# A change to a kernel

A Trainium2 kernel in raw Bass. Each change is traced through the code before it is run; then its result is given, and at the end why.

## The inputs

From the reference program:

~~~python
D_MODEL = 1024
BATCH = 1
SEQ = 512
DEPTH = 2
MEM_LEN = 256
D_MIX = D_MODEL
GLA_WIDTH = 3 * D_MIX // 8
GLA_HEADS = 4
GLA_DV = GLA_WIDTH // GLA_HEADS
GLA_DK = GLA_DV // 2
GLA_RANK = 16
GLA_TAU = 16.0
GLA_CHUNK = 64
DSA_WIDTH = 3 * D_MIX // 8
DSA_DH = 64
DSA_HEADS = DSA_WIDTH // DSA_DH
IDX_HEADS = 8
IDX_DIM = 64
TOPK_MAX = 256
Q_BLOCK = 128
CONV_CH = D_MIX - GLA_WIDTH - DSA_WIDTH
CONV_WIDTH = 31
NUM_BUCKETS = 32
MAX_DISTANCE = 128
X_HEADS = 4
X_DH = 64
N_GROUPS = 4
EXPERTS_PER_GROUP = 4
N_EXPERTS = N_GROUPS * EXPERTS_PER_GROUP
TOPK_EXPERTS = 2
D_EXPERT = 512
NORM_EPS = 1e-6
IN_SIZES = (GLA_HEADS * GLA_DK, GLA_HEADS * GLA_DK, GLA_WIDTH, GLA_RANK, GLA_WIDTH,
            DSA_WIDTH, DSA_WIDTH, DSA_WIDTH, IDX_HEADS * IDX_DIM, IDX_DIM, IDX_HEADS,
            2 * CONV_CH)
D_IN = sum(IN_SIZES)
kernel_name = "hybrid_gla_dsa_conformer_hmoe"
~~~

The reference program's inputs, by name, type and shape:

~~~text
x: float32 [1, 512, 1024]
mem: float32 [1, 256, 1024]
rel_bias: float32 [32, 6]
norm_mix: float32 [2, 1024]
w_in: float32 [2, 1024, 3416]
gla_wa2: float32 [2, 16, 192]
gla_ba: float32 [2, 192]
gla_onorm: float32 [2, 96]
dsa_qnorm: float32 [2, 64]
dsa_knorm: float32 [2, 64]
conv_w: float32 [2, 31, 256]
conv_b: float32 [2, 256]
conv_ln_g: float32 [2, 256]
conv_ln_b: float32 [2, 256]
w_out: float32 [2, 1024, 1024]
norm_x: float32 [2, 1024]
norm_mem: float32 [2, 1024]
w_cq: float32 [2, 1024, 256]
w_ckv: float32 [2, 1024, 512]
x_qnorm: float32 [2, 64]
x_knorm: float32 [2, 64]
w_co: float32 [2, 256, 1024]
norm_ffn: float32 [2, 1024]
w_rg: float32 [2, 1024, 4]
b_rg: float32 [2, 4]
w_re: float32 [2, 1024, 16]
b_re: float32 [2, 16]
w_gate: float32 [2, 16, 1024, 512]
w_up: float32 [2, 16, 1024, 512]
w_down: float32 [2, 16, 512, 1024]
~~~

## The kernel

This version passes the check below. Parts that the changes do not touch are left out, as marked.

~~~python
from contextlib import ExitStack
import concourse.bass as bass
from concourse import mybir
import numpy as np
F32 = mybir.dt.float32
I32 = mybir.dt.int32
U32 = mybir.dt.uint32
U8 = mybir.dt.uint8
F32R = mybir.dt.float32r
ALU = mybir.AluOpType
ACT = mybir.ActivationFunctionType
AX = mybir.AxisListType.X
P = 128
D, S, L, M = 1024, 512, 2, 256
KD = D // P
NT = S // P
# ... lines 17 to 34 left out
SIZES = dict(gq=GH * GK, gk=GH * GK, gv=GH * GV, lr=RANK, gr=GH * GV, dq=AH * AD, dk=AH * AD, dv=AH * AD,
# ... lines 36 to 40 left out
CHUNKS = [
    [(0, COL["ik"], ID), (ID, COL["lr"], RANK), (ID + RANK, COL["iw"], IH)],
    [(0, COL["iq"], IH * ID)],
    [(0, COL["dq"], AH * AD)],
    [(0, COL["dk"], AH * AD)],
# ... lines 46 to 52 left out
def host_constants():
    p, c = np.arange(P)[:, None], np.arange(P)[None, :]
    ident = (p == c).astype(np.float32)
    same_head = (p // 64 == c // 64).astype(np.float32)
    before = (p < c).astype(np.float32)
# ... lines 58 to 68 left out
    cf = np.concatenate([ident, same_head, before, iota, tok, steps, gated], 1)
# ... lines 70 to 98 left out
def program(nc, A, out):
    ctx = ExitStack()
    with ctx:
        def sb(name, shape, dt=F32):
            return ctx.enter_context(nc.sbuf_tensor(name, shape, dt))
# ... lines 104 to 136 left out
        ident, same_head = cf[:, 0:P], cf[:, P:2 * P]
        before, iota = cf[:, 2 * P:3 * P], cf[:, 3 * P:4 * P]
# ... lines 139 to 143 left out
        psw = ctx.enter_context(nc.psum_tensor("ps", [P, 8 * 512], F32))
        ps = [psw[:, 512 * i:512 * i + 512] for i in range(8)]
# ... lines 146 to 151 left out
        s_const, s_tables, s_line, s_toep, s_ones = (ctx.enter_context(nc.semaphore(n)) for n in (
# ... lines 153 to 162 left out
        sN = {n: sem(n) for n in (
            "proj_done", "proj_out", "dots_done", "heads_in", "rests_in",
            "relu_done", "relu_used", "causal_done", "conv_done", "sq_ready", "sum_done", "sums_root", "normed",
# ... lines 166 to 192 left out
        def engine(eng, own):
            def do(ins, mark=None, wait=True):
                s = sN[mark] if mark else own
                count[s] = count.get(s, 0) + 1
                ins.then_inc(s, 1)
                if wait:
                    eng.wait_ge(s, count[s])
            return do
        def root(do, out, src, n, mark, wait=True):
            do(nc.scalar.activation(out, src, ACT.Sqrt, bias=epst[0:out.shape[0], :], scale=1.0 / n), mark, wait=wait)
        def inverse_roots(act, do, banks, n, summed, mark, rows=P, outs=None):
            for m, bank in enumerate(banks):
                act.wait_ge(sN[summed], m + 1)
                do(nc.scalar.activation(ps[bank][0:rows, :], ps[bank][0:rows, :], ACT.Ln, bias=epst[0:rows, :], scale=1.0 / n))
            for m, bank in enumerate(banks):
                out = outs[m][0:rows, :] if outs else ps[bank][0:rows, :]
                do(nc.scalar.activation(out, ps[bank][0:rows, :], ACT.Exp, scale=-0.5), mark, wait=False)
        place = [-(-nc.sbuf_base // 32) * 32]
        def lay(name, shape, dt=F32):
            t = nc.alloc_sbuf_tensor_at(name, shape, dt, offset=place[0])
            place[0] += 4 * int(np.prod(shape[1:]))
            return t
        slots_at = place[0]
        arena = lay("arena", [P, 6 * SLOT])
        place_of_scratch = place[0]
        scratch = lay("scratch", [P, 7680])
        hT = lay("hT", [P, KD, S])
        place_of_mixg = place[0]
        mixg = lay("mixg", [P, GH, S])
        mixr = lay("mixr", [P, 5, S])
        place_of_sel = place[0]
# ... lines 224 to 229 stand in the diff
        wh = [lay(f"head_{n}", [P, c, w], F32R) for n, c, w in KINDS]
        wl = [lay(f"rest_{n}", [P, c, w], F32R) for n, c, w in KINDS]
        xg = lay("xg", [P, D])
        xh, xl = lay("xg_head", [P, KD, P], F32R), lay("xg_rest", [P, KD, P], F32R)
        he = lay("he", [P, F])
        hh, hl = lay("he_head", [P, F // P, P], F32R), lay("he_rest", [P, F // P, P], F32R)
        yb = lay("yb", [P, D])
        behind = place_of_sel + 4 * (3 * S + KD * LOADED[0])
        hot_rows = nc.alloc_sbuf_tensor_at("hot_rows", [P, NT, P], F32, offset=behind)
        hot = nc.alloc_sbuf_tensor_at("hot", [P, NT, P], F32, offset=behind + 4 * NT * P)
        up = 3 * SLOT
        SPLIT = [2, 3, 4, 5]
        iq_head = nc.alloc_sbuf_tensor_at("iq_head", [P, KD, 512], F32R, offset=place_of_scratch + 4 * 3072)
        hT_head = nc.alloc_sbuf_tensor_at("hT_head", [P, KD, S], F32R, offset=x_at)
        hT_rest = nc.alloc_sbuf_tensor_at("hT_rest", [P, KD, S], F32R, offset=slots_at + 4 * (up + 3072))
        w_head = [nc.alloc_sbuf_tensor_at(f"w_head{i}", [P, KD, 512], F32R, offset=at)
                  for i, at in enumerate((slots_at + 4 * (up + 7168), place_of_mixg))]
        w_rest = [nc.alloc_sbuf_tensor_at(f"w_rest{i}", [P, KD, 512], F32R, offset=slots_at + 4 * SLOT * i) for i in range(NSLOT)]
        ya = [[view(arena, at + D * t, D) for t in range(NT)] for at in (2 * SLOT, up + SLOT)]
        last_raw, last_head, last_rest = (w[:, :, :].rearrange("p (c a) n -> p c (a n)", a=2) for w in (raw[0], wh[0], wl[0]))
        w_first = nc.alloc_sbuf_tensor_at("w_first", [P, KD * LOADED[0]], F32, offset=place_of_sel + 4 * 3 * S)
        rsw = rs[:, :, :].rearrange("p n s -> p (n s)")
        line, onehot = view(rsw, 0, 384, rows=AH), view(rsw, 384, 384, rows=NB)
        def chunk_at(n):
            return view(arena, n % NSLOT * SLOT, KD, 512) if n else view(w_first, 0, KD, LOADED[0])
        def load_chunk(sp, l, n):
            w_in = A["w_in"][l:l + 1].rearrange("o (c p) n -> p (o c) n", p=P)
            for dst, col, width in CHUNKS[n]:
                sp.dma_start(chunk_at(n)[:, :, dst:dst + width], w_in[:, :, col:col + width]).then_inc(s_w[n % NSLOT], 16)
        def gather_rows(gp, k, t):
            gp.indirect_dma_start(out=ya[k][t], out_offset=None, in_=yrows,
# ... lines 261 to 285 left out
        def row_root(act, do, t):
            do(nc.scalar.activation(xg[:, :], x[:, t, :], ACT.Square, accum_out=small[:, t:t + 1]))
            root(do, small[:, 4 + t:5 + t], small[:, t:t + 1], D, "rows_root")
        def row_inverse(dve, do, t, mark=None):
            dve.wait_ge(sN["rows_root"], t + 1)
            do(nc.vector.reciprocal(small[:, 12 + t:13 + t], small[:, 4 + t:5 + t]), mark, wait=mark is None)
        def row_out(dve, do, l, t, q, mark):
            dve.wait_ge(sN["rows_tr"], 2 * t + q + 1)
            at = NPC * l + PC["gmix"] + 4 * q
            do(nc.vector.tensor_tensor(hT[:, 4 * q:4 * q + 4, P * t:P * t + P], ps[4 + q][:, :].rearrange("p (c t) -> p c t", t=P),
                                       vecs[:, at:at + 4].unsqueeze(2).to_broadcast([P, 4, P]), ALU.mult), mark, wait=False)
# ... lines 297 to 308 left out
        for l in range(L):
# ... lines 310 to 316 left out
            wide = [rs[:, 0, :], rs[:, 1, :], sq[:, 0, :], sq[:, 1, :]]
            ik2 = sq[:, 1, :]
# ... lines 319 to 334 left out
            dq, dk = view(scratch, 3072, 3, S), view(scratch, 4608, 3, S)
# ... lines 336 to 361 left out
            def OP_BANK(n):
                return (0, 1, 3)[n % 3]
            JOBS = [(0, 0, ID + RANK + IH, "T", "ik", 0)]
            JOBS += [(1, P * i, P, "T", "iq", i) for i in range(4)]
            JOBS += [(2, P * i, P, "T", "dq", i) for i in range(3)] + [(3, P * i, P, "T", "dk", i) for i in range(3)]
            JOBS += [(4, 0, AH * AD, "tok", "dv", i) for i in range(NT)]
            JOBS += [(5, P * i, P, "T", "gq", i) for i in range(2)] + [(5, 2 * P + P * i, P, "T", "gk", i) for i in range(2)]
            BEFORE_STEPS = len(JOBS)
            JOBS += [(6, P * i, P, "T", "ca", i) for i in range(2)] + [(6, CC + P * i, P, "T", "cg", i) for i in range(2)]
            JOBS += [(7, 0, GH * GV, "tok", "gv", i) for i in range(NT)]
            JOBS += [(None, 0, P, "kt", "kt", i) for i in range(2)]
            JOBS += [(8, 0, P, "T", "gr", 0)] + [(None, 0, P, "upd", "upd", c) for c in range(3)]
            JOBS += [(8, P, P, "T", "gr", 1)] + [(None, 0, GV, "o", "o", h) for h in range(2)]
            JOBS += [(8, 2 * P, P, "T", "gr", 2)] + [(None, 0, GV, "o", "o", h) for h in range(2, GH)]
            NJ = len(JOBS)
            def k_of(chunk):
                return chunk % NSLOT
            def chunks_loaded(chunk):
                return 16 * sum(len(CHUNKS[c]) for c in range(k_of(chunk), chunk + 1, NSLOT))
            def done(name):
                return max(n for n, j in enumerate(JOBS) if j[4] == name) + 1
            DEST = dict(iq=lambda i: iq[:, i, :],
                        ca=lambda i: cin[:, i, CW - 1:], cg=lambda i: csig[:, i, :], dq=lambda i: dq[:, i, :],
                        dk=lambda i: dk[:, i, :], dv=lambda i: dv[:, i, :], gq=lambda i: gq[:, i, :],
                        gk=lambda i: gk[:, i, :], gv=lambda i: gv[:, i, :], gr=lambda i: gr[:, i, :],
                        kt=lambda i: kdecT[:, :, i, :])
            AFTER_IDX = done("iq")
            STEPS = [(i, h) for i in range(NT) for h in range(AH)]
# ... lines 390 to 395 stand in the diff
            parts, pace = [], 0.0
            for n in range(BEFORE_STEPS, NJ):
                for c in range(KD if JOBS[n][0] is not None else 1):
                    parts.append((n, c))
            total = sum(LENGTH[JOBS[n][4]] for n, c in parts)
            work_of, left, spent = [], list(parts), 0.0
            for n in range(NS):
                pace += EARLY_US if n < EARLY else (total - EARLY * EARLY_US) / (LAST_FILLED - EARLY)
                mine = []
                while left and (spent < pace or n == NS - 1) and not (JOBS[left[0][0]][4] == "o" and n < FIRST_O):
                    mine.append(left.pop(0))
                    spent += LENGTH[JOBS[mine[-1][0]][4]]
                work_of.append(mine)
            def ended_in(n):
                return [j for j, c in work_of[n] if c == (KD if JOBS[j][0] is not None else 1) - 1]
            def step_of(job):
                return next(n for n in range(NS) if job in ended_in(n))
            PRODUCTS = [None] + [(v, e) for v in range(NLEV) for e in range(2)]
            NP = len(PRODUCTS)
            FACTORED = step_of(done("cg") - 1) + 1
            STATES = step_of(done("upd") - 1) + 1
            FIRST_TAP, LAST_TAP, MEAN = step_of(done("cg") - 1) + 1, 21, 22
            def taps_of(n):
                a, b = (max(0, min(2 * CW, 2 * CW * (m - FIRST_TAP) // (LAST_TAP + 1 - FIRST_TAP))) for m in (n, n + 1))
                return range(a, b)
            def head_rows(h):
                pieces = [(r, 32, (GV * h + r) // P, (GV * h + r) % P) for r in range(0, GV, 32)]
                return [(0, GV, 0, 0)] if h == 0 else [(0, 64, 1, 64), pieces[2]] if h == 2 else pieces
# ... lines 424 to 426 left out
            def _(sp):
# ... lines 428 to 437 left out
                for n in range(NSLOT, len(CHUNKS)):
                    sp.wait_ge(sN["proj_done"], max(m for m, j in enumerate(JOBS) if j[0] == n - NSLOT) + 1)
                    load_chunk(sp, l, n)
                    if n == NSLOT and l == 0:
                        sp.wait_ge(s_line, 2)
                        sp.dma_start(bline.rearrange("(h j) -> h j", j=384), line).then_inc(s_toep, 16)
                        sp.wait_ge(s_toep, 16)
                        sp.dma_start(skew[0:P * AH * 384].rearrange("(p i) -> p i", p=P),
                                     bass.AP(tensor=bline.tensor, offset=0, ap=[[0, P], [1, AH * 384]])).then_inc(s_toep, 16)
                        sp.wait_ge(s_toep, 32)
                        sp.dma_start(bfar[:, :], A["rel_bias"][NB - 1:NB, :].to_broadcast([P, AH]))\
                          .then_inc(s_toep, 16)
                        sp.dma_start(toep[:, :, :], bass.AP(tensor=skew.tensor, offset=P - 1,
                                                            ap=[[AH * 384 - 1, P], [384, AH], [1, 2 * P]])).then_inc(s_toep, 16)
# ... lines 452 to 462 left out
                sp.wait_ge(sN["proj_done"], done("o"))
                sp.dma_start(view(arena, 0, GC, D), w[:, 0:GC, :]).then_inc(sN["wo_in"], 16)
                sp.dma_start(wo[KD - 1], w[:, KD - 1, :]).then_inc(sN["wo_in"], 16)
                sp.wait_ge(sN["proj_done"], NJ)
                sp.dma_start(mem, A["mem"][0].rearrange("(n p) d -> p n d", p=P)).then_inc(sN["mem_in"], 16)
                sp.wait_ge(sN["pv_done"], NS)
                sp.dma_start(wckv, layer("w_ckv").rearrange("o (c p) n -> p (o c) n", p=P)).then_inc(sN["wckv_in"], 16)
                if l == 0:
                    sp.wait_ge(s_zero, 32)
            @block.tensor
            def _(pe):
                if l == 0:
                    pe.wait_ge(s_const, 16)
                    for t in range(NT):
                        row_turned(pe, t)
                        idle_products(2)
                pe.wait_ge(sN["rows_hT"], NT)
                pe.wait_ge(sN["rows_hA"], NT)
                def split_project(n):
                    chunk, col, width, kind, name, i = JOBS[n]
                    wl = w_rest[k_of(chunk)]
                    if chunk == 1:
                        wh = iq_head
                        pe.wait_ge(sN["heads_in"], 3 + i)
                        if i:
                            pe.wait_ge(sN["rests_in"], i)
                    else:
# ... lines 490 to 496 stand in the diff
                        if kind == "T":
                            o, at = ps[n % 2][0:width, :], slice(col, col + width)
                            pairs = ((wh[:, c, at], hT_head[:, c, :]), (wl[:, c, at], hT_head[:, c, :]), (wh[:, c, at], hT_rest[:, c, :]))
                        else:
                            o, at, tile = ps[n % 2][:, 0:width], slice(col, col + width), slice(P * i, P * i + P)
                            pairs = ((hT_head[:, c, tile], wh[:, c, at]), (hT_head[:, c, tile], wl[:, c, at]), (hT_rest[:, c, tile], wh[:, c, at]))
                        for a, (lhs, rhs) in enumerate(pairs):
                            last = nc.tensor.matmul(o, lhs, rhs, start=(c == 0 and a == 0), stop=(c == KD - 1 and a == 2))
                    last.then_inc(sN["proj_done"], 1)
                def project(n, chunks=range(KD)):
                    chunk, col, width, kind, name, i = JOBS[n]
                    k = chunk % NSLOT
                    first = JOBS.index(next(j for j in JOBS if j[0] == chunk))
                    if n == first and 0 in chunks:
                        pe.wait_ge(s_w[k], 16 * sum(len(CHUNKS[c]) for c in range(k, chunk + 1, NSLOT)))
                    if n >= 2 and 0 in chunks:
                        pe.wait_ge(sN["proj_out"], n - 1)
                    w = chunk_at(chunk)
                    if chunk == 1 or chunk in SPLIT:
                        split_project(n)
                        return
                    for c in chunks:
                        if kind == "T":
                            last = nc.tensor.matmul(ps[n % 2][0:width, :], w[:, c, col:col + width], hT[:, c, :],
                                                    start=(c == 0), stop=(c == KD - 1))
                        else:
                            last = nc.tensor.matmul(ps[n % 2][:, 0:width], hT[:, c, P * i:P * i + P],
# ... lines 524 to 570 left out
                            o = ps[2][:, at:at + 64].rearrange("p (n w) -> p n w", w=HALVES[v])
                            k = lev[v % 2][r, h // 2, P * c:P * c + P]
                            q = k.rearrange("p (n w) -> p n w", w=2 * HALVES[v])[:, :, HALVES[v]:]
                            last = nc.tensor.matmul(o, k, q, start=True, stop=True)
                    last.then_inc(sN["lev_mm"], 1)
                for n in range(done("ik") + 1):
                    project(n)
                if l == 0:
                    pe.wait_ge(s_tables, 64)
                    nc.tensor.matmul(ps[4][0:AH, 0:384], small[0:NB, 56:56 + AH], onehot, start=True, stop=True)\
                      .then_inc(s_line, 1)
                pe.wait_ge(sN["proj_out"], done("ik"))
                for i in range(2):
                    nc.tensor.matmul(ps[6 + i][:, :], wa2[:, i, :], lrT, start=True, stop=True).then_inc(sN["a_done"], 1)
                for i in range(NT):
                    last = nc.tensor.transpose(ps[5][:, (RANK + IH) * i:(RANK + IH) * (i + 1)], lrwT[:, P * i:P * i + P],
                                               ident[0:RANK + IH, 0:RANK + IH])
                last.then_inc(sN["iw_t"], 1)
                for n in range(done("ik") + 1, AFTER_IDX):
                    project(n)
                pe.wait_ge(sN["proj_out"], AFTER_IDX)
                pe.wait_ge(sN["sig_abs"], 2)
                pe.wait_ge(sN["iw_out"], 1)
                for n, (i, h) in enumerate(DOTS):
                    if n >= 4:
                        pe.wait_ge(sN["relu_done"], n - 3)
                    r = pair_rows(h, ID)
                    nc.tensor.matmul(ps[4 + n % 4][:, 0:P * (i + 1)], iq[r, h // 2, P * i:P * i + P],
# ... lines 599 to 605 stand in the diff
                for n in range(6):
                    project(AFTER_IDX + 1 + n)
                    head_sum(n)
                for n in range(AFTER_IDX + 7, BEFORE_STEPS):
                    project(n)
                pe.wait_ge(sN["normed"], 6)
                pe.wait_ge(sN["proj_out"], done("dv"))
                def logits(n):
                    i, h = STEPS[n]
                    r = pair_rows(h, AD)
                    if n >= 2:
                        pe.wait_ge(sN["lg_out"], n - 1)
                    nc.tensor.matmul(ps[4 + n % 2][:, 0:P * (i + 1)], dq[r, h // 2, P * i:P * i + P],
                                     dk[r, h // 2, 0:P * (i + 1)], start=True, stop=True).then_inc(sN["lg_done"], 1)
                def turn(n):
                    i, h = STEPS[n]
                    pe.wait_ge(sN["p_norm"], n + 1)
                    if n >= 2:
                        pe.wait_ge(sN["pt_out"], n - 1)
                    for j in range(i + 1):
                        last = nc.tensor.transpose(ps[6 + n % 2][:, P * j:P * j + P], lg[:, n % 2, P * j:P * j + P], ident)
                    last.then_inc(sN["pt_done"], 1)
                def values(n):
                    i, h = STEPS[n]
                    pe.wait_ge(sN["pt_out"], n + 1)
                    if h == 0 and i:
                        pe.wait_ge(sN["tile_out"], i)
                    for j in range(i + 1):
# ... lines 634 to 687 left out
            def _(act):
                do = engine(act, ca_)
                if l == 0:
                    act.dma_start(cf[:, :], A["cf"]).then_inc(s_const, 16)
# ... lines 692 to 697 left out
                def evacuate(n):
                    chunk, col, width, kind, name, i = JOBS[n]
                    act.wait_ge(sN["proj_done"], n + 1)
                    if kind == "o":
                        for r, rows, c, at in head_rows(i):
                            last = nc.scalar.activation(mixg[at:at + rows, c, :], ps[n % 2][r:r + rows, :], ACT.Copy)
                        last.then_inc(sN["proj_out"], 1)
                        if i:
                            act.wait_ge(sN["proj_out"], n + 1)
                            do(nc.scalar.activation(wide[i - 1], mixg[:, i - 1, :], ACT.Square), "squares", wait=False)
                        return
                    if kind == "upd":
                        act.wait_ge(sN["at_zero"], 2)
                        src = ps[n % 2][:, 0:384].rearrange("p (i d) -> p i d", i=2)
                        for e in range(2):
                            at = (slice(64 * e, 64 * e + GK), slice(0, 2), slice(GV * e, GV * e + GV))
                            last = nc.scalar.activation(st[at[0], i, at[1], at[2]], src[at], ACT.Copy)
# ... lines 715 to 720 left out
                    nc.scalar.activation(DEST[name](i), src, ACT.Copy, scale=scale).then_inc(sN["proj_out"], 1)
# ... lines 722 to 724 left out
                def rows_head():
# ... lines 726 to 729 left out
                    for c in (slice(0, 4), slice(4, KD)):
                        nc.scalar.activation(hT_head[:, c, :], hT[:, c, :], ACT.Copy).then_inc(sN["heads_in"], 1)
                def iq_heads():
                    act.wait_ge(s_w[1], chunks_loaded(1))
                    for i in range(4):
                        at = slice(P * i, P * i + P)
                        nc.scalar.activation(iq_head[:, :, at], chunk_at(1)[:, :, at], ACT.Copy).then_inc(sN["heads_in"], 1)
                def chunk_head(m):
                    chunk, w = SPLIT[m], LOADED[SPLIT[m]]
                    act.wait_ge(s_w[k_of(chunk)], chunks_loaded(chunk))
                    if m == 1:
                        act.wait_ge(sN["dots_done"], len(DOTS))
                    if m >= 2:
                        act.wait_ge(sN["proj_done"], done(("dq", "dk")[m - 2]))
                    nc.scalar.activation(w_head[m % 2][:, :, 0:w], chunk_at(chunk)[:, :, 0:w], ACT.Copy).then_inc(sN["heads_in"], 1)
                rows_head()
                iq_heads()
                act.wait_ge(sN["proj_done"], 1)
                nc.scalar.activation(lrwT, ps[0][ID:ID + RANK + IH, :], ACT.Copy)
                for r in range(0, P, ID):
                    last = nc.scalar.activation(ik2[r:r + ID, :], ps[0][0:ID, :], ACT.Copy)
                last.then_inc(sN["proj_out"], 1)
                evacuate(done("ik"))
                chunk_head(0)
                for i in range(2):
                    act.wait_ge(sN["a_done"], i + 1)
                    act.wait_ge(sN["sig_abs"], i + 4)
                    do(nc.scalar.activation(ld[:, i, :], b[:, i, :], ACT.Abs))
                    do(nc.scalar.activation(ld[:, i, :], ld[:, i, :], ACT.Exp, scale=-1.0))
                    do(nc.scalar.activation(ld[:, i, :], ld[:, i, :], ACT.Ln, bias=ones[:, 0:1]), "sig_ln")
                for n in range(done("ik") + 1, AFTER_IDX):
                    evacuate(n)
                act.wait_ge(sN["b_ready"], 2)
                for n, (i, h) in enumerate(DOTS):
                    act.wait_ge(sN["dots_done"], n + 1)
                    if n >= 4:
                        act.wait_ge(sN["relu_used"], n - 3)
# ... lines 767 to 778 stand in the diff
                evacuate(AFTER_IDX + 6)
                for n in range(6):
                    act.wait_ge(sN["sum_done"], n + 1)
                    e, by = (epsq, float(AD)) if n < 3 else (epst, 1.0)
                    do(nc.scalar.activation(ps[QK_SUMS[n]], ps[QK_SUMS[n]], ACT.Ln, bias=e[:, :], scale=by / AD))
                evacuate(AFTER_IDX + 7)
                for n in range(6):
                    do(nc.scalar.activation(ps[QK_SUMS[n]], ps[QK_SUMS[n]], ACT.Exp, scale=-0.5), "sums_root", wait=False)
                for n in range(AFTER_IDX + 8, BEFORE_STEPS):
                    evacuate(n)
                def exps(n):
                    i, h = STEPS[n]
                    act.wait_ge(sN["lg_out"], n + 1)
                    s = lg[:, n % 2, 0:P * (i + 1)]
                    nc.scalar.activation(s, s, ACT.Exp, bias=small[:, 8 + n % 2:9 + n % 2],
                                         accum_out=small[:, 10 + n % 2:11 + n % 2]).then_inc(sN["exp_done"], 1)
                def turned(n):
                    i, h = STEPS[n]
                    act.wait_ge(sN["pt_done"], n + 1)
                    if n >= 2:
                        act.wait_ge(sN["pv_done"], n - 1)
                    nc.scalar.activation(pT[:, n % 2, 0:P * (i + 1)], ps[6 + n % 2][:, 0:P * (i + 1)], ACT.Copy)\
                      .then_inc(sN["pt_out"], 1)
                def tile_output(i):
                    act.wait_ge(sN["pv_done"], AH * (i + 1))
                    nc.scalar.activation(mixr[:, 0:3, P * i:P * i + P], ps[3][:, 0:3 * P].rearrange("p (c t) -> p c t", t=P),
                                         ACT.Copy).then_inc(sN["tile_out"], 1)
                def level_decays(v):
# ... lines 807 to 810 left out
                    do(nc.scalar.activation(d[:, :, :half], d[:, :, :half], ACT.Exp, scale=-1.0), "lev_e", wait=False)
                exps(0)
                for n in range(NS):
# ... lines 814 to 818 left out
                    if n == FACTORED:
                        act.wait_ge(sN["el_done"], 1)
                        do(nc.scalar.activation(kdec, kdec, ACT.Exp, scale=-1.0), "decays", wait=False)
                        do(nc.scalar.activation(qexp, b, ACT.Exp), "decays", wait=False)
# ... lines 823 to 827 left out
                for i in range(2):
                    act.wait_ge(sN["cen_done"], i + 1)
                    do(nc.scalar.activation(csq[:, i, :], mixr[:, 3 + i, :], ACT.Square), "squares", wait=False)
                tile_output(NT - 1)
                for j in range(GC):
                    act.wait_ge(sN["osum"], j + 1)
                    do(nc.scalar.activation(ps[4 + j], ps[4 + j], ACT.Ln, bias=epst[:, :], scale=1.0 / GV), wait=False)
                act.wait_ge(sN["conv_sums"], 2)
                do(nc.scalar.activation(ps[2], ps[2], ACT.Ln, bias=epst[:, :], scale=1.0 / CC))
                for j in range(GC):
                    do(nc.scalar.activation(wide[j], ps[4 + j], ACT.Exp, scale=-0.5), "roots", wait=False)
                do(nc.scalar.activation(ps[2], ps[2], ACT.Exp, scale=-0.5), "roots", wait=False)
                act.wait_ge(sN["proj_out"], NJ)
                for j in range(GC):
                    do(nc.scalar.activation(gr[:, j, :], gr[:, j, :], ACT.Silu), "gr_ready", wait=False)
                for i in range(2):
                    act.wait_ge(sN["cnorm"], i + 1)
                    do(nc.scalar.activation(mixr[:, 3 + i, :], mixr[:, 3 + i, :], ACT.Silu, scale=pc("clg", i), bias=pc("clb", i)), "gr_ready",
                       wait=False)
            @block.vector
            def _(dve):
                do = engine(dve, cv_)
                if l == 0:
# ... lines 851 to 854 left out
                    dve.wait_ge(s_const, 16)
# ... lines 856 to 866 left out
                def rows_rests(c):
                    do(nc.vector.tensor_tensor(hT_rest[:, c, :], hT[:, c, :], hT_head[:, c, :].bitcast(F32), ALU.subtract), "sig_abs", wait=False)
# ... lines 869 to 871 left out
                do(nc.vector.tensor_tensor(w_rest[1][:, :, 0:P], chunk_at(1)[:, :, 0:P], iq_head[:, :, 0:P].bitcast(F32), ALU.subtract), "sig_abs",
                   wait=False)
# ... lines 874 to 884 left out
                for i in range(2):
                    dve.wait_ge(sN["sig_ln"], i + 1)
                    do(nc.vector.scalar_tensor_tensor(b[:, i, :], b[:, i, :], 0.0, ld[:, i, :], ALU.min, ALU.subtract))
# ... lines 888 to 909 left out
                for n in range(6):
                    t = (dq if n < 3 else dk)[:, n % 3, :]
                    dve.wait_ge(sN["sums_root"], n + 1)
                    do(nc.vector.scalar_tensor_tensor(t, t, pc("dqn" if n < 3 else "dkn"), ps[QK_SUMS[n]][:, :], ALU.mult, ALU.mult),
# ... lines 914 to 941 left out
                def differences(v):
# ... lines 943 to 946 left out
                    do(nc.vector.tensor_tensor(halves(lev[v % 2], half), bv, bv[:, :, half - 1:half].to_broadcast([P, 2 * S // (2 * half), 2 * half]),
                                               ALU.subtract), "lev_d")
# ... lines 949 to 968 left out
                def decay_to_end():
                    dve.wait_ge(sN["proj_out"], done("cg"))
                    bc = halves(b, P // 2)
                    do(nc.vector.tensor_tensor(halves(kdec, P // 2), bc, bc[:, :, P - 1:P].to_broadcast([P, 2 * NT, P]), ALU.subtract), "el_done")
# ... lines 973 to 1002 left out
                    if n == STATES:
                        states()
                    for m in taps_of(n):
                        conv_tap(m)
                    if n == LAST_TAP:
                        do(nc.vector.memset(small[:, 60:61], 0.0), "conv_done")
                dve.wait_ge(sN["conv_sums"], 1)
                for i in range(2):
                    do(nc.vector.scalar_tensor_tensor(mixr[:, 3 + i, :], ps[2], -1.0 / CC, mixr[:, 3 + i, :], ALU.mult, ALU.add), "cen_done")
                for j in range(GC):
                    dve.wait_ge(sN["roots"], j + 1)
                    do(nc.vector.scalar_tensor_tensor(mixg[:, j, :], mixg[:, j, :], pc("onorm", j), wide[j], ALU.mult, ALU.mult))
                dve.wait_ge(sN["roots"], GC + 1)
                for i in range(2):
                    do(nc.vector.tensor_tensor(mixr[:, 3 + i, :], mixr[:, 3 + i, :], ps[2], ALU.mult), "cnorm")
                for j in range(GC):
                    dve.wait_ge(sN["gr_ready"], j + 1)
                    do(nc.vector.tensor_tensor(mixg[:, j, :], mixg[:, j, :], gr[:, j, :], ALU.mult), "odone")
            @block.gpsimd
            def _(gp):
                do = engine(gp, cp_)
                def iq_rest(i):
                    at = slice(P * i, P * i + P)
                    gp.wait_ge(sN["heads_in"], 3 + i)
                    nc.gpsimd.tensor_tensor(w_rest[1][:, :, at], chunk_at(1)[:, :, at], iq_head[:, :, at].bitcast(F32), ALU.subtract)\
                      .then_inc(sN["rests_in"], 1)
                def chunk_rest(m):
                    gp.wait_ge(sN["heads_in"], 7 + m)
# ... lines 1031 to 1036 stand in the diff
                if l == 0:
                    gp.wait_ge(s_toep, 64)
                for i in range(NT):
                    gp.wait_ge(sN["relu_used"], IH * (i + 1))
# ... lines 1041 to 1048 stand in the diff
                    gp.wait_ge(sN["lev_e"], v + 1)
                    d = halves(lev[v % 2], half)[:, :, :half]
                    do(nc.gpsimd.tensor_tensor(d, halves(gk, half)[:, :, :half], d, ALU.mult), "lev_k")
                for n, (i, h) in enumerate(STEPS):
                    if n >= 2:
                        gp.wait_ge(sN["lg_out"], n - 1)
                    if h == 0:
                        gp.wait_ge(sN["sel_done"], i + 1)
                    near = 2 if i else 1
                    w0 = P * (i + 1 - near)
                    if w0:
                        do(nc.gpsimd.tensor_scalar(bm[:, n % 2, 0:w0], sel[:, i, 0:w0], bfar[:, h:h + 1], None, ALU.add))
                    do(nc.gpsimd.tensor_tensor(bm[:, n % 2, w0:P * (i + 1)], sel[:, i, w0:P * (i + 1)],
                                               toep[:, h, 2 * P - P * near:2 * P], ALU.add), "bm_done")
                    if n == 1:
                        gp.wait_ge(sN["proj_out"], done("gk"))
                        do(nc.gpsimd.memset(AT, 0.0), "at_zero")
                        do(nc.gpsimd.tensor_tensor(lev[1], gq, gk, ALU.mult), "lev_k")
                    if n >= 4 and n % 2 == 0 and (n - 4) // 2 < NLEV:
                        level_keys((n - 4) // 2)
                    if n == STATES - 1:
                        gp.wait_ge(sN["proj_done"], done("kt"))
                        do(nc.gpsimd.memset(st, 0.0), "at_zero")
            def part(q, j):
                n = KINDS[q][1] // 2
                return slice(n * j, n * j + n)
            def split(q, j, n):
                return (s_split[q], 2 * n + j) if q < 2 else (s_split[3 - j], n)
# ... lines 1077 to 1094 left out
            def weights_head(act, q, n, before):
                for j in range(2):
# ... lines 1097 to 1099 left out
                    nc.scalar.activation(wh[q][:, part(q, j), :], raw[q][:, part(q, j), :], ACT.Copy).then_inc(s_head[q], 1)
            def weights_rest(dve, q, j, n):
                dve.wait_ge(s_head[q], 2 * n + j)
                c = part(q, j)
                nc.vector.tensor_tensor(wl[q][:, c, :], raw[q][:, c, :], wh[q][:, c, :].bitcast(F32), ALU.subtract).then_inc(s_split[q], 1)
            def rows_head(act, half, n, again=True):
# ... lines 1106 to 1108 left out
                for c in range(4 * half, 4 * half + 4):
                    last = nc.scalar.activation(xh[:, c, :], ps[4 + half][:, P * (c % 4):P * (c % 4) + P], ACT.Copy, scale=pc("gffn", c))
                last.then_inc(sN["blk_xh"], 1)
            def rows_rest(dve, half, n):
                dve.wait_ge(sN["blk_xh"], 2 * n - 1 + half)
                for c in range(4 * half, 4 * half + 4):
                    last = nc.vector.scalar_tensor_tensor(xl[:, c, :], ps[4 + half][:, P * (c % 4):P * (c % 4) + P], pc("gffn", c),
                                                          xh[:, c, :].bitcast(F32), ALU.mult, ALU.subtract)
# ... lines 1117 to 1157 left out
            def _(pe):
# ... lines 1159 to 1195 left out
                def head_sums(n):
                    pe.wait_ge(sN["sq_ready"], NORMS + n + 1)
                    nc.tensor.matmul(ps[X_SUMS[n]], same_head, sq[:, n % 2, :], start=True, stop=True)\
# ... lines 1199 to 1325 left out
            def _(act):
# ... lines 1327 to 1329 left out
                def squares(m, rows, t):
                    do(nc.scalar.activation(xn[:, m % 2, :], rows[:, t, :], ACT.Square, accum_out=small[:, m - MM:m - MM + 1]))
# ... lines 1332 to 1339 left out
                def head_squares(n, src):
# ... lines 1341 to 1343 left out
                    do(nc.scalar.activation(sq[:, n % 2, :], src, ACT.Square), "sq_ready", wait=False)
                for n in range(3):
                    head_squares(n, ps[(4, 2, 3)[n]])
                for n in range(3):
                    act.wait_ge(sN["sum_done"], NORMS + n + 1)
                    do(nc.scalar.activation(wide[n], ps[X_SUMS[n]], ACT.Ln, bias=epst[:, :], scale=1.0 / XD), wait=False)
                lns = count[ca_]
                for n in range(3):
                    act.wait_ge(ca_, lns - 2 + n)
                    do(nc.scalar.activation(wide[n], wide[n], ACT.Exp, scale=-0.5), "sums_root", wait=False)
                act.wait_ge(sN["cp_done"], 4)
                do(nc.scalar.activation(cv, ps[5].rearrange("p (i n) -> p i n", i=2), ACT.Copy), "cp_out", wait=False)
# ... lines 1356 to 1364 left out
                def turned(t):
# ... lines 1366 to 1368 left out
                    do(nc.scalar.activation(cpT[t % 2].rearrange("p j h t -> p (j h t)"), psw[:, 6 * 512:8 * 512], ACT.Copy), "c_pto", wait=False)
                def tile_output(t):
# ... lines 1371 to 1373 left out
                    do(nc.scalar.activation(coT[t % 2], ps[0][:, 2 * P * (t % 2):2 * P * (t % 2) + 2 * P].rearrange("p (c t) -> p c t", t=P),
                                            ACT.Copy), "c_o", wait=False)
                def row_squares(t):
                    act.wait_ge(sN["x_cross"], 2 * t + 2)
                    do(nc.scalar.activation(xnf[t], x[:, t, :], ACT.Square, accum_out=small[:, 44 + t:45 + t]))
                def first_head(j):
                    act.wait_ge(s_raw[0][j], 16)
                    nc.scalar.activation(wh[0][:, part(0, j), :], raw[0][:, part(0, j), :], ACT.Copy).then_inc(s_head[0], 1)
# ... lines 1382 to 1401 left out
                for t in range(NT):
                    do(nc.scalar.activation(xnf[t], x[:, t, :], ACT.Copy, scale=small[:, 52 + t:53 + t]), "f_xn", wait=False)
                act.wait_ge(sN["r_lin"], 1)
                do(nc.scalar.activation(rout[:, :, 24:28], rout[:, :, 24:28], ACT.Exp), "r_exp", wait=False)
# ... lines 1406 to 1410 left out
            def _(dve):
# ... lines 1412 to 1519 left out
                do(V.tensor_tensor(R(24, 28), R(0, 4), spread(R(40, 41), 4), ALU.subtract))
                do(V.tensor_tensor(R(44, 45), R(43, 44), R(42, 43), ALU.subtract), "r_lin")
# ... lines 1522 to 1524 left out
                for t in range(NT):
                    do(V.tensor_scalar(one_first[:, t, :], iota, rout[:, t, 100:101], rout[:, t, 80:81], ALU.is_equal, ALU.mult),
                       "r_one" if t == NT - 1 else None, wait=False)
# ... lines 1528 to 1536 left out
                w = sq[0:1, :, :].rearrange("p a b -> p (a b)")[:, 0:NBC * E].rearrange("p (b e) -> p b e", e=E)
# ... lines 1538 to 1543 left out
                do(V.tensor_tensor(exc, cum, nbk, ALU.subtract))
# ... lines 1545 to 1568 left out
            def _(gp):
                for t in range(NT):
                    gp.wait_ge(s_hr[t], 16)
                gp.wait_ge(sN["slots_done"], 1)
                gp.indirect_dma_start(out=xg[:, :], out_offset=None, in_=hrows,
# ... lines 1574 to 1609 left out
            def _(gp):
                def gather():
                    gp.indirect_dma_start(out=xg[:, :], out_offset=None, in_=hrows,
                                          in_offset=bass.IndirectOffsetOnAxis(ap=idx[:, :], axis=0)).then_inc(s_ga[l], 16)
                def rest(n):
                    gp.wait_ge(s_head[2], 2 * n)
                    c = part(2, 0)
                    nc.gpsimd.tensor_tensor(wl[2][:, c, :], raw[2][:, c, :], wh[2][:, c, :].bitcast(F32), ALU.subtract)\
                      .then_inc(s_split[3], 1)
                def rows(n, copied):
                    gp.wait_ge(sN["x_free"], n - 1)
                    gp.nop(nofuse=True)
                    nc.gpsimd.tensor_copy(idx[:, :], slot_tok[:, bass.ds(n - 1, 1)]).then_inc(sN["idx"], 1)
                    gp.wait_ge(sN["idx"], copied)
                    gp.nop(nofuse=True)
                    gather()
                with gp.Fori(1, last_two_out(gp)) as k:
                    rows(k + 2, k)
                    rest(k)
                last, second_last = block_count(gp), last_two_out(gp)
                rest(second_last)
                gp.wait_ge(s_head[2], 2 * last)
                c = part(2, 0)
                nc.gpsimd.tensor_tensor(last_rest[:, c, :], last_raw[:, c, :], last_head[:, c, :].bitcast(F32), ALU.subtract)\
                  .then_inc(s_split[3], 1)
                gp.wait_ge(s_ys, 16 * last)
                gp.wait_ge(*split(2, 1, second_last))
                gp.wait_ge(s_used[1], last)
                gp.nop(nofuse=True)
                for t in range(NT):
                    gather_rows(gp, LOW, t)
                    gather_rows(gp, HIGH, t)
# ... lines 1642 to 1725 left out
            def _(act):
# ... lines 1727 to 1730 left out
                def h_head(n):
                    act.wait_ge(sN["blk_htr"], n)
                    nc.scalar.activation(hh[:, :, :], ps[6][:, :].rearrange("p (c t) -> p c t", t=P), ACT.Copy)                          .then_inc(sN["blk_hh"], 1)
                def outputs(n):
                    act.wait_ge(s_used[2], n)
                    act.wait_ge(s_ys, 16 * n)
                    nc.scalar.activation(yb[:, 0:512], ps[2][:, :], ACT.Copy).then_inc(sN["y_read"], 1)
# ... lines 1738 to 1740 left out
                def second_half(do, t):
                    act.wait_ge(sN["rows_tr"], 2 * t + 2)
                    at = NPC * (l + 1) + PC["gmix"]
                    for c in range(4, KD):
                        ins = nc.scalar.activation(hT[:, c, P * t:P * t + P], ps[5][:, P * (c - 4):P * (c - 4) + P], ACT.Copy,
                                                   scale=vecs[:, at + c:at + c + 1])
                    do(ins, "rows_hA", wait=False)
# ... lines 1748 to 1754 left out
                nc.scalar.activation(hot[:, :, :], ps[7].rearrange("p (t n) -> p t n", n=P), ACT.Copy).then_inc(sN["hot_in"], 1)
# ... lines 1756 to 1770 left out
                for j in range(2):
                    act.wait_ge(s_raw[0][j], 16 * last + 16)
                    nc.scalar.activation(last_head[:, part(2, j), :], last_raw[:, part(2, j), :], ACT.Copy).then_inc(s_head[2], 1)
# ... lines 1774 to 1779 left out
                for q in range(2):
                    act.wait_ge(s_used[2], last + q)
                    nc.scalar.activation(yb[:, 512 * q:512 * q + 512], ps[2 + q], ACT.Copy).then_inc(sN["y_read"], 1)
                if l + 1 < L:
                    do = engine(act, ca_)
                    for t in range(NT):
# ... lines 1786 to 1789 left out
                        if t < 2:
                            act.wait_ge(sN["rows_inv"], t + 1)
                            do(nc.scalar.activation(xn[:, t % 2, :], x[:, t, :], ACT.Copy, scale=small[:, 12 + t:13 + t]), "rows_xn", wait=False)
                    second_half(do, NT - 1)
            @block.vector
            def _(dve):
                dve.sem_inc(sN["y_read"], 2)
                def h_rest(n):
                    dve.wait_ge(sN["blk_hh"], n)
                    nc.vector.tensor_tensor(hl[:, :, :], ps[6][:, :].rearrange("p (c t) -> p c t", t=P), hh[:, :, :].bitcast(F32),
                                            ALU.subtract).then_inc(sN["blk_hl"], 1)
# ... lines 1801 to 1816 left out
                def gates_made(do):
# ... lines 1818 to 1837 left out
                    do(V.tensor_scalar(R(147, 148), R(141, 142), first_of_last, None, ALU.subtract))
                    do(V.scalar_tensor_tensor(early.unsqueeze(2), R(147, 148), 0.0, gates[:, :, 1:2], ALU.is_lt, ALU.mult))
                    for t in range(NT):
                        do(V.tensor_scalar(hot_rows[:, t, :], iota, rout[:, t, 147:148], None, ALU.is_equal),
                           "hot_one" if t == NT - 1 else None, wait=False)
# ... lines 1843 to 1856 left out
                def scaled(do, t):
# ... lines 1858 to 1860 left out
                    do(nc.vector.tensor_scalar(xn[:, t % 2, :], x[:, t, :], small[:, 12 + t:13 + t], None, ALU.mult), "rows_xn", wait=False)
                def rest_last(c):
                    nc.vector.tensor_tensor(last_rest[:, c, :], last_raw[:, c, :], last_head[:, c, :].bitcast(F32), ALU.subtract)\
# ... lines 1864 to 1907 left out
~~~

## The check

Each version is built for the chip and then run in the instruction-level simulator with its race detector on. The run must end, and the outputs must be finite and agree with the reference within bounds. A version can fail by a data race, a semaphore race, a deadlock, NaN or inf, wrong values, a read of memory that it has not written, or a refusal by the build. The simulator fills memory that was never written with NaN and refuses most reads of bytes that still belong to an earlier tile. The race detector takes semaphore waits and drains, with what follows from them, as order. Queue order serves between TensorE's matmuls and transposes, except in the row-tile case below; on another engine it does not order a compute instruction's write after an earlier compute instruction's read, whatever the distance. It also counts as data races, when nothing orders them, two engines on one PSUM bank and 32-partition quadrant, reads included; two matmuls from different row tiles of one tiling mode into one bank and quadrant; and two Pool instructions in which different Q7 cores both read or both write the same 16 partitions, the cores being counted from each operand's start partition. A wait on an engine's compute instruction covers its earlier compute instructions. Most reads of SBUF or PSUM bytes last written under another tensor's name are refused, padding included.

## Change 1, to the kernel above

~~~diff
--- before.py
+++ after.py
@@ -224,6 +224,10 @@
         sel = lay("sel", [P, NT, S])
         sq = lay("sq", [P, 2, S])
         rs = lay("rs", [P, 2, S])
+        sq_at = place_of_sel + 4 * NT * S
+        sq_head = nc.alloc_sbuf_tensor_at("sq_head", [P, 2, S], F32R, offset=sq_at + 4 * 2 * S)
+        sq_rest = nc.alloc_sbuf_tensor_at("sq_rest", [P, 2, S], F32R, offset=sq_at)
+        same_head_r = nc.alloc_sbuf_tensor_at("same_head_r", [P, P], F32R, offset=place_of_scratch + 4 * 2048)
         KINDS = (("w_gate", KD, F), ("w_up", KD, F), ("w_down", F // P, D))
         place[0] = slots_at + 3 * 4 * SLOT
         raw = [view(arena, i * SLOT, c, w) for i, (_, c, w) in enumerate(KINDS)]
@@ -390,6 +394,7 @@
             NS = len(STEPS)
             DOTS = [(i, h) for i in range(NT) for h in range(IH)]
             QK_SUMS = [2, 3, 4, 5, 6, 7]
+            SQ_R = [6, 7, 8, 10, 11, 12]
             NORMS = len(QK_SUMS)
             LENGTH = dict(ca=0.87, cg=0.87, gr=0.87, gv=0.65, kt=0.6, upd=0.7, o=1.5)
             EARLY, EARLY_US, LAST_FILLED, FIRST_O = 4, 6.5, 22, 18
@@ -490,7 +495,7 @@
                         m = SPLIT.index(chunk)
                         wh = w_head[m % 2]
                         pe.wait_ge(sN["heads_in"], 7 + m)
-                        pe.wait_ge(sN["rests_in"], 4 + m)
+                        pe.wait_ge(sN["rests_in"], (4, 5, 9, 13)[m])
                     for c in range(KD):
                         if name == "iq" and i == 0 and c % 4 == 0:
                             pe.wait_ge(sN["sig_abs"], 3 if c else 2)
@@ -599,7 +604,9 @@
                                      ik2[r, 0:P * (i + 1)], start=True, stop=True).then_inc(sN["dots_done"], 1)
                 def head_sum(n):
                     pe.wait_ge(sN["sq_ready"], n + 1)
-                    nc.tensor.matmul(ps[QK_SUMS[n]][:, :], same_head, sq[:, n % 2, :], start=True, stop=True)\
+                    nc.tensor.matmul(ps[QK_SUMS[n]][:, :], same_head_r[:, :], sq_head[:, n % 2, :], start=True, stop=False)
+                    pe.wait_ge(sN["rests_in"], SQ_R[n])
+                    nc.tensor.matmul(ps[QK_SUMS[n]][:, :], same_head_r[:, :], sq_rest[:, n % 2, :], start=False, stop=True)\
                       .then_inc(sN["sum_done"], 1)
                 project(AFTER_IDX)
                 pe.wait_ge(sN["relu_done"], len(DOTS))
@@ -767,12 +774,15 @@
                     nc.scalar.activation(relu[:, n % 4, 0:P * (i + 1)], ps[4 + n % 4][:, 0:P * (i + 1)], ACT.Relu,
                                          scale=ID ** -0.5).then_inc(sN["relu_done"], 1)
                 chunk_head(1)
+                if l == 0:
+                    act.wait_ge(s_toep, 64)
                 for n in range(6):
                     evacuate(AFTER_IDX + n)
                     act.wait_ge(sN["proj_out"], AFTER_IDX + n + 1)
                     if n >= 2:
                         act.wait_ge(sN["sum_done"], n - 1)
-                    do(nc.scalar.activation(sq[:, n % 2, :], (dq if n < 3 else dk)[:, n % 3, :], ACT.Square), "sq_ready", wait=False)
+                    do(nc.scalar.activation(sq[:, n % 2, :], (dq if n < 3 else dk)[:, n % 3, :], ACT.Square))
+                    do(nc.scalar.activation(sq_head[:, n % 2, :], sq[:, n % 2, :], ACT.Copy), "sq_ready", wait=False)
                     if n == 2:
                         chunk_head(2)
                 chunk_head(3)
@@ -1031,6 +1041,9 @@
                     k, w = k_of(SPLIT[m]), LOADED[SPLIT[m]]
                     nc.gpsimd.tensor_tensor(w_rest[k][:, :, 0:w], chunk_at(SPLIT[m])[:, :, 0:w], w_head[m % 2][:, :, 0:w].bitcast(F32),
                                             ALU.subtract).then_inc(sN["rests_in"], 1)
+                if l == 0:
+                    gp.wait_ge(s_const, 16)
+                nc.gpsimd.tensor_copy(same_head_r[:, :], same_head)
                 for i in range(1, 4):
                     iq_rest(i)
                 chunk_rest(0)
@@ -1041,8 +1054,17 @@
                     s = sel[:, i, P * i:P * i + P]
                     do(nc.gpsimd.affine_select(out=s, in_=s, pattern=[[-1, P]], compare_op=ALU.is_ge, fill=NEG, base=0,
                                                channel_multiplier=1), "causal_done")
-                for m in range(1, len(SPLIT)):
-                    chunk_rest(m)
+                def square_rest(n):
+                    gp.wait_ge(sN["sq_ready"], n + 1)
+                    nc.gpsimd.tensor_tensor(sq_rest[:, n % 2, :], sq[:, n % 2, :], sq_head[:, n % 2, :].bitcast(F32), ALU.subtract)\
+                      .then_inc(sN["rests_in"], 1)
+                chunk_rest(1)
+                for n in range(3):
+                    square_rest(n)
+                chunk_rest(2)
+                for n in range(3, 6):
+                    square_rest(n)
+                chunk_rest(3)
                 def level_keys(v):
                     half = HALVES[v]
                     gp.wait_ge(sN["proj_out"], done("gk"))
~~~

### Trace

1. The hunks, in diff order.
- Layout: `sq_head` at `sq_at + 4*2*S`, `sq_rest` at `sq_at`, `same_head_r` at float 2048 of `scratch`, all F32R.
- `SQ_R` = 6, 7, 8, 10, 11, 12.
- `split_project`: the `rests_in` threshold becomes (4, 5, 9, 13)[m].
- `head_sum`: one fp32 product becomes two F32R products into the same bank, 2 to 7.
- ScalarE: at l == 0 a wait on `s_toep` 64; the Square now waits for itself, and a Copy to `sq_head` carries `sq_ready`.
- Pool start: wait `s_const`, then copy `same_head` to `same_head_r`.
- Pool later: `square_rest(0..2)` goes between chunk rests 1 and 2, and `square_rest(3..5)` between 2 and 3.

2. Addresses. `sel` takes 4*4*512 = 8192 bytes, so `sq_at` is exactly the start of `sq`. `sq` takes 4096 bytes, so `sq_head` is exactly `rs`, and `sq_rest` lies on `sq`. `same_head_r` takes 512 bytes, floats 2048 to 2175 of `scratch`. `iq_head` starts at float 3072 and `dq` at 3072, `dk` at 4608, so none of these touches it. What the left-out views put at floats 2048 to 2175 is not printed. No allocation grows.

3. Does `sq_head` on `rs` destroy something live? At l == 0 `line` and `onehot` are views of `rsw`. `onehot` is read by the matmul that raises `s_line`; `line` by the first DMA on `s_toep`. SP issues that DMA after `s_line` 2. The four DMAs on `s_toep` total 64, and ScalarE waits for 64 before the first write of `sq_head`, which covers both reads. `wide[0]` and `wide[1]` are `rs`, but their first printed writes in this block come in `evacuate` of "o" jobs. At that point ScalarE has waited `sum_done` 6, so every `sq_head` read is over. Closed for the printed uses.

4. Can the new ScalarE wait stop the kernel? SP reaches the table DMAs after `proj_done` of chunk 0's job and after loading chunk NSLOT. It needs nothing that ScalarE does after the new wait in the printed lines. The second `s_line` increment is in a left-out line. Pool already waits for 64 before its causal loop, but that alone does not place the increment before this ScalarE point. No printed ScalarE instruction after the wait raises `s_line`. Nothing printed makes a cycle.

5. Counts on `rests_in`. `iq_rest(1..3)` gives 1 to 3 and `chunk_rest(0)` gives 4. `chunk_rest(1)` gives 5, squares 0 to 2 give 6, 7, 8, `chunk_rest(2)` gives 9, squares 3 to 5 give 10, 11, 12, and `chunk_rest(3)` gives 13. Both tables match. `heads_in` is not incremented by the square heads, so 7 + m remains right. All printed `rests_in` increments come from Pool in one order, so no value can be met by a different mixture.

6. Progress through the loops.
- Start: `project(AFTER_IDX)` is dq0, needing heads 7 and rests 4, both available before the squares.
- n = 0: PE projects dq1, then waits `sq_ready` 1 and rests 6. Pool gets there after its causal loop and `chunk_rest(1)`, which needs heads 8 from `chunk_head(1)`, issued before the first Square.
- n = 2: PE projects dk0 (m = 1) with rests 5, then sums square 2 with rests 8. ScalarE's third Square needs only `sum_done` 1.
- After square 2: ScalarE runs `chunk_head(2)`, waiting for the dq projections, which precede dk0 on PE. This gives heads 9 and lets Pool make rest 9.
- n = 3: `head_sum(3)` waits for 10. Square 3 needs `sum_done` 2, already reachable, so Pool continues.
- n = 5: PE projects dv0 (m = 2), needing 9, then sums square 5 with 12. ScalarE evacuates dk2, needs `sum_done` 4, and makes square 5 without dv0's evacuation.
- Last: of the projections, `chunk_head(3)` waits for dk's only; Pool's 13 follows, and the gq projection takes it.

Could the causal loop be held by these sums? It waits `relu_used` up to 32, and ScalarE has produced every relu before the new code. The producer of `relu_used` is left out. No printed cycle appears.

7. Ordering on the square buffers. Square n writes `sq[:, n % 2]`, waits on its own semaphore, and Copy reads it, so the read after write is closed. For n = 2 the earlier users of slot 0 are Copy 0, `square_rest(0)` and two matmuls. ScalarE waits `sum_done` 1; that increment is on the second matmul, issued after the PE wait on rests 6, which follows Pool's read and write. The same wait protects `sq_head` slot 0. For n = 5 `sum_done` 4 covers slot 1 from n = 3. The write of `sq[:, 1]` at n = 1 replaces `ik2`; `chunk_head(1)` had waited for all of `dots_done`, and its readers are those dot products.

8. Names and in-place use. Pool reads `sq` and writes `sq_rest` over the same addresses with the same pattern, each partition staying on its own core. PE reads `sq_rest` under that name. The next reader of `sq` follows a full new Square into the slot. All operands start at partition 0 in 128-partition tensors, so Pool cores do not cross. Two `sq_rest` writes to one slot have a `sq_ready` wait between them that follows `sum_done`. Closed.

9. Who orders `same_head_r`? The Pool copy has no increment. It precedes `iq_rest(1)`, whose `rests_in` 1 PE awaits for iq job 1, and a wait on a compute instruction covers the engine's earlier compute instructions. The source `cf` is covered by `s_const` 16 at l == 0 and stays after that. The copy is renewed in each layer before the reads. Whether a left-out line writes the same `scratch` floats meanwhile cannot be read.

10. Legality and values. Both matmul operands are F32R, the moving width is 512, and the output is one full bank in fp32. Pool touches only SBUF. start=True clears the bank's bits and overwrites; start=False then adds on the same columns, as the Trainium skill's PSUM page describes for `first_mm` and the following matmul. No other matmul goes into that bank between them. The mask is 0 or 1, exact in any rounding; head plus rest reconstructs the square closely. `sum_done` sits on the second product, so `Ln` never sees the partial sum and ScalarE does not enter the bank early. `sq_ready` remains one per square, so the later `NORMS + n + 1` waits hold.

11. Weighing. The riskiest new access is the `sq_head` write over `rs`, closed at l == 0 by `act.wait_ge(s_toep, 64)`. The counts, slot reuse and PE accumulation all close. The residual doubt is the left-out tenant of `scratch` near float 2048 and any unseen early use of `rs`. The forecast is that the version passes.

Verdict before the run: it passes the check (chance of passing: 79 in 100).

### Result

The version failed with a data race.

~~~text
RaceCondition: Single-core race (core 0)
WRITE(same_head_r_59) without proper synchronization with prior op READ(rest_w_gate_63) which is PE instruction #2630, but this WRITE is only synchronized with PE instructions through #2622.
Prior Instruction I-4641 :  PE Matmult out=[dt.float32@ps_set+1024:[[4096, 128], [1, 512]]] in=[dt.float32r@rest_w_gate_63_set+2048:[[4096, 128], [1, 512]], dt.float32r@he_head_70_set+256:[[512, 128], [1, 128]]] start_tensor_calc=False stop_tensor_calc=False tile_size=(128, 128) tile_position=(0, 0) 
Current Instruction I-7791 :  PL TensorCopy out=[dt.float32r@same_head_r_59_set:[[128, 128], [1, 128]]] in=[dt.float32@cf_set+128:[[1250, 128], [1, 128]]] 
~~~

## Trying a fix

The write is layer 1's Pool copy into `same_head_r`. The prior read is PE #2630 in layer 0's last expert block: element offset 2048 of `rest_w_gate` and 256 of `he_head` are chunk 2, first half, of `last_rest`. Pool's order reaches only #2622. `wl[0]` likely starts with `scratch` (`SLOT` is left out, likely 4096), so this read covers floats 2048 to 2559 and `same_head_r` takes 2048 to 2175. The added copy precedes every layer-1 wait on Pool; `s_const` guards its source, not its place. A repair that only moves the copy must order it after that product, yet before `rests_in` 4. After the `iq_rest` loop it follows `heads_in` 6 from ScalarE, which had awaited `s_used[2]` at `last + 1`. No other added write comes this early.

~~~diff
--- before.py
+++ after.py
@@ -1044,7 +1044,7 @@
                 if l == 0:
                     gp.wait_ge(s_const, 16)
-                nc.gpsimd.tensor_copy(same_head_r[:, :], same_head)
                 for i in range(1, 4):
                     iq_rest(i)
+                nc.gpsimd.tensor_copy(same_head_r[:, :], same_head)
                 chunk_rest(0)
                 if l == 0:
~~~

ScalarE's `iq_head` writes likely land on chunk 3 of the same `rest_w_gate`, read after #2630, and caused no race before, so `heads_in` 6 should carry the order. The copy still precedes `chunk_rest(0)`, whose `rests_in` 4 PE awaits before `head_sum(0)`. No count changes, and no wait is added. The remaining risk is another layer-1 overlap, such as `sq_head` over `hot`, or a value bound; both look smaller than the case for passing. Chance of passing: 88 in 100.

The patched version passed the check.

The run confirms that the later place orders the copy and that no second fault hid behind it; the patched version was not run on a chip. It is a cure: only the copy moves, no line of the change is lost. The link from `s_used[2]` through `heads_in` rests on a left-out PE increment. The patch gives up making the copy while Pool awaits ScalarE's heads.

## Why change 1 failed

Off TensorE, a compute instruction's write to overlaid bytes must be ordered, by its own engine's waits or drains or through those of other engines, after the earlier reads and writes of those bytes, the previous layer's included. Before the change Pool's first write in a layer, in `iq_rest(1)`, stood behind `heads_in` 4. Pool's tail waits on `s_ys` and `s_used[1]` do not cover the last product. The Trainium skill's big-picture page calls unsynchronised access by independent engines a real hazard: on a chip, mask values could enter the down product's weights.

The trace in hindsight. Steps 2 and 9 failed. Step 2 compared `same_head_r` only with `iq_head`, `dq` and `dk`, and concluded "none of these touches it", which holds for those three but leaves out `wl[0]`. Step 9 noted that "The copy is renewed in each layer before the reads", but tested only the later readers, never the previous layer's last readers of those bytes. Both steps put the remaining doubt on left-out lines.

The printed code pointed to the tenant. `place[0] = slots_at + 3 * 4 * SLOT` is a context line of the first hunk, and the `wh` and `wl` buffers are laid from there. With the likely `SLOT` of 4096, the three `wh` buffers end where `scratch` starts. Step 11 then named `sq_head` over `rs` as the riskiest access instead of this one.

To carry over. When an unguarded write into overlaid memory is added at the head of an engine's per-layer program, sum the whole layout to find every tenant of those bytes. Then check, for each layer after the first, that the waits before the write, direct or through other engines, cover the previous layer's last reads and writes of those bytes.
